# A change to a kernel

A Trainium2 kernel in raw Bass. Each change is traced through the code before it is run; then its result is given, and at the end why.

## The inputs

From the reference program:

~~~python
D_MODEL = 1024
BATCH = 1
SEQ = 256
DEPTH = 2
GRID_W = 64
CTX_LEN = 256
D_INNER = 2 * D_MODEL
SSD_WIDTH = D_INNER // 2
SSD_HEAD_DIM = 64
SSD_HEADS = SSD_WIDTH // SSD_HEAD_DIM
SSD_GROUPS = 2
SSD_STATE = 128
SSD_TAPS = 5
SSD_CHUNK = 128
CONF_WIDTH = D_INNER // 4
CONF_TAPS = 31
SC_WIDTH = D_INNER // 4
SC_TAPS = 3
D_FF = 2816
N_MOD = 9
MACARON_WEIGHT = 0.5
EPS = 1e-6
GN = SSD_GROUPS * SSD_STATE
XBC_WIDTH = SSD_WIDTH + 2 * GN
SSD_IN = XBC_WIDTH + 2 * SSD_HEADS
IN_WIDTH = SSD_IN + SSD_WIDTH + 2 * CONF_WIDTH + 3 * SC_WIDTH
kernel_name = "hybrid_ssd_conformer_shortconv_dit_block"
_drawn_inputs = setup_inputs
def setup_inputs(seed: int = 0) -> dict:
    key = jax.random.key(seed)
    ks = iter(jax.random.split(key, 32))
    nrm = lambda shape, s: jax.random.normal(next(ks), shape, jnp.float32) * s
    L = DEPTH
    dt0 = jnp.exp(jax.random.uniform(next(ks), (L, 2, SSD_HEADS), jnp.float32, np.log(1e-3), np.log(1e-1)))
    return {
        'x': nrm((BATCH, SEQ, D_MODEL), 1.0),
        'c': nrm((BATCH, D_MODEL), 1.0),
        'ctx': nrm((BATCH, CTX_LEN, D_MODEL), 1.0),
        'c_ctx': nrm((D_MODEL,), 1.0),
        'w_mod': nrm((L, D_MODEL, N_MOD * D_MODEL), D_MODEL ** -0.5),
        'b_mod': nrm((L, N_MOD * D_MODEL), 0.02),
        'norm_pre': 1.0 + nrm((L, 3, D_MODEL), 0.05),
        'norm_post': 1.0 + nrm((L, 3, D_MODEL), 0.05),
        'ffn_w_gate': nrm((L, 2, D_MODEL, D_FF), D_MODEL ** -0.5),
        'ffn_w_up': nrm((L, 2, D_MODEL, D_FF), D_MODEL ** -0.5),
        'ffn_w_down': nrm((L, 2, D_FF, D_MODEL), D_FF ** -0.5),
        'w_in': nrm((L, D_MODEL, IN_WIDTH), D_MODEL ** -0.5),
        'ssd_conv_w': nrm((L, SSD_TAPS, XBC_WIDTH), SSD_TAPS ** -0.5),
        'ssd_conv_b': nrm((L, XBC_WIDTH), 0.02),
        'ssd_dt_bias': dt0 + jnp.log(-jnp.expm1(-dt0)),
        'ssd_a_log': jnp.log(jax.random.uniform(next(ks), (L, 2, SSD_HEADS), jnp.float32, 1.0, 16.0)),
        'ssd_d': 1.0 + nrm((L, SSD_HEADS), 0.1),
        'ssd_norm': 1.0 + nrm((L, SSD_WIDTH), 0.05),
        'conf_conv_w': nrm((L, CONF_TAPS, CONF_WIDTH), CONF_TAPS ** -0.5),
        'conf_conv_b': nrm((L, CONF_WIDTH), 0.02),
        'conf_ln_g': 1.0 + nrm((L, CONF_WIDTH), 0.05),
        'conf_ln_b': nrm((L, CONF_WIDTH), 0.02),
        'sc_conv_w': nrm((L, SC_TAPS, SC_WIDTH), SC_TAPS ** -0.5),
        'sc_conv_b': nrm((L, SC_WIDTH), 0.02),
        'w_out': nrm((L, D_INNER, D_MODEL), D_INNER ** -0.5),
    }
def setup_inputs(seed=0):
    import zlib
    import numpy as np
    out = dict(_drawn_inputs(seed))
    spreads = {}
    factors = {'ssd_conv_b': 7.398,
     'ssd_d': 6.263,
     'ssd_norm': 3.129,
     'conf_conv_b': 8.0,
     'conf_ln_g': 5.852,
     'conf_ln_b': 35.163,
     'sc_conv_b': 7.854,
     'ctx': 4.19}
    for name, (base, spread) in spreads.items():
        noise = np.random.default_rng([zlib.crc32(name.encode()), seed]).standard_normal(out[name].shape)
        drawn = base * np.exp(spread * noise) if base else spread * noise
        out[name] = jnp.asarray(drawn.astype(out[name].dtype))
    for name, factor in factors.items():
        out[name] = (out[name] * factor).astype(out[name].dtype)
    return out
~~~

## The kernel

This version passes the check below. Parts that the changes do not touch are left out, as marked.

~~~python
from contextlib import ExitStack
import concourse.bass as bass
from concourse import mybir
F32 = mybir.dt.float32
F32R = mybir.dt.float32r
ALU = mybir.AluOpType
ACT = mybir.ActivationFunctionType
P = 128
CTX = 256
TOK = 512
TT = TOK // P
GRID = 64
# ... lines 13 to 17 left out
        self.sem, self.base, self.count = sem, 0, 0
    def inc(self, n=1):
        self.count += n
        return self.sem
    def at(self, k):
        return k + self.base if not isinstance(k, int) or k > 0 else self.base
# ... lines 24 to 34 left out
def r32(ap):
    return ap.bitcast(F32)
def panel_src(w, k0, kn, c0):
    return w[k0 * P:(k0 + kn) * P, bass.ds(c0, 2 * P)].rearrange("(k p) n -> p k n", p=P)
def load_panel(K, sp, slot, src, kn):
    sp.dma_start(K.raw[:, slot, 0:kn, :], src).then_inc(K.raw_full[slot].inc(16), 16)
def weight_hi(K, act, panel_k, slot, half, kn, nth):
    act.wait_ge(K.raw_full[slot].sem, K.raw_full[slot].landed(panel_k))
    act.wait_ge(K.half_done.sem, K.half_done.at(nth - 1))
    ins = K.nc.scalar.activation(K.wh[:, half, 0:kn, :], K.raw[:, slot, 0:kn, half * P:half * P + P],
                                 ACT.Copy)
    ins.then_inc(K.hi_done.inc(), 1)
def weight_lo(K, dve, slot, half, kn, nth):
    dve.wait_ge(K.hi_done.sem, K.hi_done.at(nth + 1))
# ... lines 49 to 54 stand in the diff
    for half in range(2):
        ins = K.nc.scalar.activation(K.wh[:, half, :, :], K.raw[:, 0, :, half * P:half * P + P], ACT.Copy)
        ins.then_inc(K.hi_done.inc(), 1)
def split_ahead_dve(K, dve):
    for half in range(2):
        dve.wait_ge(K.hi_done.sem, K.hi_done.own(1 - half))
# ... lines 61 to 69 stand in the diff
        h, l = xh(k)[:, t0:t0 + tn], xl(k)[:, t0:t0 + tn]
        K.nc.tensor.matmul(bank[:, 0:tn], K.wh[:, half, k, :], h, start=first and k == 0, stop=False)
        K.nc.tensor.matmul(bank[:, 0:tn], K.wh[:, half, k, :], l, start=False, stop=False)
        ins = K.nc.tensor.matmul(bank[:, 0:tn], K.wl[:, half, k, :], h, start=False, stop=last and k == kn - 1)
        if after_k and k < kn - 1:
            after_k(k)
    ins.then_inc(K.half_done.inc(), 1)
def product_first_pair(K, pe, banks, uh, ul, tok):
    t0, tn = tok
    behind = 3
    pe.wait_ge(K.lo_done.sem, K.lo_done.at(2))
    for step in range(8 + behind):
        for half, k in ((0, step), (1, step - behind)):
# ... lines 83 to 97 left out
    ins = K.nc.scalar.activation(K.mod_split[:, 0], K.raw_mod[:, :, parity * P:parity * P + P], ACT.Copy)
# ... lines 99 to 101 left out
    ins = K.nc.vector.tensor_tensor(K.mod_split[:, 1], K.raw_mod[:, :, parity * P:parity * P + P],
                                    r32(K.mod_split[:, 0]), ALU.subtract)
# ... lines 104 to 113 left out
        ins = K.nc.tensor.matmul(out, cond, split[:, :, k, :], start=h == group_h and k == 0, stop=True, skip_group_check=True)
    ins.then_inc(K.mod_mm.inc(), 1)
def mod_rows_dve(K, dve, h, group):
# ... lines 117 to 122 left out
    K.nc.vector.tensor_tensor(rows, rows, parts[:, 1], ALU.add).then_inc(K.mod_row.inc(), 1)
# ... lines 124 to 127 left out
        ins = K.nc.tensor.transpose(K.bank[7][:, t * P:t * P + P], K.rows[:, t * P:t * P + P], K.ident[:, :])
    ins.then_inc(K.mod_fold.inc(), 1)
def mod_out_dve(K, dve, layer, q, panels, group):
# ... lines 131 to 133 left out
    bias = K.par[:, layer, 0, q:q + 2 * panels].rearrange("p (j t) -> p t j", t=2)
    for t in range(2):
        ins = K.nc.vector.tensor_tensor(out[:, t], turned[:, t, :, 0:2], bias[:, t].unsqueeze(2).to_broadcast([P, panels, 2]), ALU.add)
# ... lines 137 to 139 left out
        ins = K.nc.vector.tensor_tensor(out[:, t], out[:, t], turned[:, t, :, 2:4], ALU.add)
# ... lines 141 to 143 left out
        ins = K.nc.tensor.matmul(K.bank[5][:, t:t + 1], src[:, t * P:t * P + P], K.ones[:, 0:1],
                                 start=first and t == 0, stop=last, skip_group_check=True)
    ins.then_inc(K.stat_done.inc(), 1)
def pair_sums_dve(K, dve, squares, tok, i, nth):
    a, b = squares[:, 2 * i, 0:tok[1]], squares[:, 2 * i + 1, 0:tok[1]]
    dve.wait_ge(K.square_ready.sem, K.square_ready.at(8 * nth + 2 * i + 2))
    K.nc.vector.tensor_tensor(a, a, b, ALU.add).then_inc(K.pair_ready.inc(), 1)
def pair_sums_pe(K, pe, squares, tok, nth):
    for i in range(4):
        pe.wait_ge(K.pair_ready.sem, K.pair_ready.at(4 * nth + i + 1))
        sums_pe(K, pe, squares[:, 2 * i, :], tok, i == 0, i == 3)
def rstd_dve(K, dve, tok, width, stats, nth):
    n = tok[1] // P
    dve.wait_ge(K.stat_done.sem, K.stat_done.at(stats))
    ins = K.nc.vector.tensor_scalar(K.ms[:, 0:n], K.bank[5][:, 0:n], 1.0 / width, EPS, ALU.mult, ALU.add)
# ... lines 159 to 161 left out
    dve.wait_ge(K.rstd_ready.sem, K.rstd_ready.at(nth))
    ins = K.nc.vector.tensor_tensor(
        K.diag[:, 0:n, :], K.ident[:, :].unsqueeze(1).to_broadcast([P, n, P]),
        K.rstd[:, 0:n].unsqueeze(2).to_broadcast([P, n, P]), ALU.mult)
    ins.then_inc(K.diag_ready.inc(), 1)
def rstd_act(K, act, tok, nth):
    n = tok[1] // P
    act.wait_ge(K.ms_ready.sem, K.ms_ready.at(nth))
    K.nc.scalar.activation(K.rstd[:, 0:n], K.ms[:, 0:n], ACT.Sqrt).then_inc(K.rstd_ready.inc(), 1)
def rstd_pe(K, pe, tok, nth):
    n = tok[1]
    pe.wait_ge(K.diag_ready.sem, K.diag_ready.at(nth))
    ins = K.nc.tensor.matmul(K.bank[6][:, 0:n], K.ones[:, :],
                             K.diag[:, 0:n // P, :].rearrange("p t n -> p (t n)"), start=True, stop=True)
# ... lines 176 to 181 left out
        ins = K.nc.scalar.activation(squares[:, j, 0:tn], K.res[:, j, t0:t0 + tn], ACT.Square)
# ... lines 183 to 191 left out
def prenorm_act(K, act, layer, which, tok, un_buf, uh):
    t0, tn = tok
    for j in range(8):
        un = un_buf[:, j % 2, :]
        act.wait_ge(K.un_ready.sem, K.un_ready.at(j + 1))
        for s in range(2):
            if s * CTX >= t0:
                a = s * CTX - t0
                ins = K.nc.scalar.activation(un[:, a:a + CTX], un[:, a:a + CTX], ACT.Identity, scale=K.gain[:, j, s:s + 1],
                                             bias=K.mod[:, layer, 24 * which + j, s:s + 1])
# ... lines 202 to 204 left out
def prenorm_dve(K, dve, layer, which, tok, un_buf, uh, ul):
# ... lines 206 to 209 left out
        ins = nc.vector.tensor_tensor(un_buf[:, j % 2, 0:tn], K.res[:, j, t0:t0 + tn], K.bank[6][:, 0:tn], ALU.mult)
        ins.then_inc(K.un_ready.inc(), 1)
    scale = K.mod[:, layer, 8 * (3 * which + 1):8 * (3 * which + 2), :]
    nc.vector.tensor_scalar(K.gain[:, :, :], scale, 1.0, None, ALU.add).then_inc(K.dve_step.inc(), 1)
    dve.wait_ge(K.dve_step.sem, K.dve_step.own())
    g = K.par[:, layer, 0, 72 + 8 * which:80 + 8 * which].unsqueeze(2).to_broadcast([P, 8, 2])
    nc.vector.tensor_tensor(K.gain[:, :, :], K.gain[:, :, :], g, ALU.mult).then_inc(K.dve_step.inc(), 1)
# ... lines 217 to 222 left out
        ins = nc.vector.tensor_tensor(ul[:, j, t0:t0 + tn], un_buf[:, j % 2, 0:tn], r32(uh[:, j, t0:t0 + tn]), ALU.subtract)
        ins.then_inc(K.ul_ready.inc(), 1)
def post_gain_dve(K, dve, layer, which, weight):
# ... lines 226 to 228 left out
    nc.vector.tensor_scalar(K.pgain[:, :, :], gate, weight, None, ALU.mult).then_inc(K.dve_step.inc(), 1)
    dve.wait_ge(K.dve_step.sem, K.dve_step.own())
    g = K.par[:, layer, 0, 96 + 8 * which:104 + 8 * which].unsqueeze(2).to_broadcast([P, 8, 2])
    nc.vector.tensor_tensor(K.pgain[:, :, :], K.pgain[:, :, :], g, ALU.mult).then_inc(K.pgain_ready.inc(), 1)
# ... lines 233 to 242 left out
def post_tile_dve(K, dve, j, tok):
# ... lines 244 to 246 left out
    total, more = K.sq[:, 0, 0:tok[1]], K.sq[:, 1, 0:tok[1]]
    K.nc.vector.tensor_tensor(total, total, more, ALU.add).then_inc(K.sq_added.inc(), 1)
POOL_TILES = 5
def residual_dve(K, dve, tok, y, stats, nth, norm_follows, norms_before):
    t0, tn = tok
    def normed(tiles):
        for j in tiles:
            K.nc.vector.tensor_tensor(y[:, j, 0:tn], y[:, j, 0:tn], K.bank[6][:, 0:tn], ALU.mult).then_inc(K.yr_ready.inc(), 1)
    def add(tiles):
# ... lines 256 to 264 left out
    dve.wait_ge(K.rb_ready.sem, K.rb_ready.at(nth))
# ... lines 266 to 277 left out
        ins = K.nc.gpsimd.tensor_tensor(K.res[:, j, t0:t0 + tn], K.res[:, j, t0:t0 + tn], y[:, j, 0:tn], ALU.add)
# ... lines 279 to 286 left out
        ins = K.nc.scalar.activation(y[:, j, 0:tn], K.res[:, j, t0:t0 + tn], ACT.Square)
# ... lines 288 to 295 left out
class OutProduct:
    def __init__(self, K, w, parts, order, xh, xl, tok, xtok, y, halves, panels, stats, norms, norm_follows, gain, mods=0,
                 mod_h=0, mod_layer=0, mod_q=0):
        self.K, self.w, self.parts, self.xh, self.xl, self.tok, self.xtok, self.y = K, w, parts, xh, xl, tok, xtok, y
# ... lines 300 to 306 left out
        self.first = [p == min(q for q in range(len(order)) if order[q][0] == order[p][0]) for p in range(len(order))]
        self.last = [p == max(q for q in range(len(order)) if order[q][0] == order[p][0]) for p in range(len(order))]
    def src(self, p):
        pair, part = self.order[p]
        return panel_src(self.w, self.kstart[part], self.parts[part], 2 * P * pair), self.parts[part]
    def sp(self, sp, following):
        K = self.K
        for p in range(self.n_panels):
            if p < self.mods // 2:
                load_mod(K, sp, K.w_mod[self.mod_layer], self.mod_q + 2 * p, self.mod_h // 2 + p)
            if p + 2 < self.n_panels:
                src, kn = self.src(p + 2)
            elif p + 2 - self.n_panels < len(following):
                src, kn = following[p + 2 - self.n_panels]
# ... lines 321 to 325 left out
        K, n = self.K, 0
# ... lines 327 to 352 left out
        K = self.K
# ... lines 354 to 370 left out
        K = self.K
# ... lines 372 to 392 left out
def feed_forward(K, layer, which, tok, mod_layer, mod_q, mods_loop, mods_down, following):
# ... lines 394 to 400 left out
    with ExitStack() as mem:
# ... lines 402 to 421 left out
        def _(sp):
            def next_panels(i, gate, up):
                sp.wait_ge(K.lo_done.sem, K.lo_done.at(4 * i + 2))
# ... lines 425 to 427 left out
                sp.wait_ge(K.lo_done.sem, K.lo_done.at(4 * i + 4))
# ... lines 429 to 543 left out
CHUNKS = 2
class ScanPlan:
    def __init__(self, last):
# ... lines 547 to 552 stand in the diff
        return u % 2, 2 * seq + n // 8 % CHUNKS, 4 * (u // 2)
    def unit_steps(self):
        steps, at = [], 0
        for seq in self.seqs:
            at += CHUNKS + 1 + len(self.states[seq])
            for c in range(CHUNKS if self.with_y[seq] else 0):
# ... lines 559 to 562 left out
    def prev(seq, c, d):
        first = c == 0 if d == 0 else c == 1
# ... lines 565 to 567 left out
XBC_T, Z_T, GRP_T = 12, 8, 4
# ... lines 569 to 573 left out
HALVES = [(kind, 2 * pair + half) for kind, pair in
# ... lines 575 to 581 left out
NH = len(HALVES)
FIRST_VALUE = [HALVES.index(("value", t)) for t in range(0, GRP_T, 2)]
XBC_AT = HALVES.index(("xbc", 0))
DT_AT = 6
SCAN_AT = XBC_AT + XBC_T + 2
TAPS_XBC, TAPS_DT, TAPS_SCAN = (1, 1), (8, 8), (3, 3)
SCAN_LEAD = 2
Z_AT = HALVES.index(("z", 0))
# ... lines 590 to 599 left out
DECAYS = 4
def mix_in(K, M, layer, last, following):
    nc = K.nc
    plan = ScanPlan(last)
    part = LATENT if last else FULL
    p0, pn = part
    steps_per_half = 2 if last else 4
    with ExitStack() as mem:
        def sb(name, shape, dt=F32):
            return mem.enter_context(nc.sbuf_tensor(f"{name}_{layer}", shape, dt))
# ... lines 610 to 612 left out
        spc = sb("sc_pad_ctx", [P, 2, CTX + 2])
        spx = sb("sc_pad_x", [P, 2, TOK - CTX + 2 * GRID])
        gate = sb("gate", [P, 2, TOK])
        with ExitStack() as early:
            def sb_early(name, shape, dt=F32):
                return early.enter_context(nc.sbuf_tensor(f"{name}_{layer}", shape, dt))
# ... lines 619 to 636 left out
        btm = sb("b_tm", [P, CHUNKS, 2 * P])
# ... lines 638 to 647 left out
        fm = lambda tile, t: M.xbc[:, tile, t * P:t * P + P]
        state = {"init": init, "mid": mid}
        @block.sync
        def _(sp):
            src = K.w_in[layer][:, DT0:DT0 + 32].rearrange("(k p) n -> p k n", p=P)
            sp.dma_start(wdt[:, :, :], src).then_inc(K.dtw_in.inc(16), 16)
            steps = plan.unit_steps()
# ... lines 655 to 661 stand in the diff
                    sp.dma_start(cum_rows[:, :], cumt[:, :]).then_inc(K.cumt_saved.inc(16), 16)
                    sp.wait_ge(K.cumt_saved.sem, K.cumt_saved.at(16))
                done = steps_per_half * (2 * p + 2 - SCAN_AT) if 2 * p + 2 < Z_AT else len(steps) + steps[-1]
                while 2 * p >= DT_AT + 8 and asked < len(steps) and (asked < DECAYS or steps[asked - DECAYS] < done):
                    d, t, h = plan.unit(asked)
# ... lines 667 to 670 left out
                    slot = asked % DECAYS
                    sp.dma_start(e[:, slot, :, :].rearrange("p h l -> p (h l)"), rows).then_inc(K.decay_in[slot].inc(16), 16)
                    asked += 1
        @block.gpsimd
# ... lines 675 to 682 stand in the diff
                    pool.wait_ge(K.xd_ready.sem, K.xd_ready.at(4 * turns))
                    pool.wait_ge(K.state_mm.sem, K.state_mm.at(states))
                    for g in range(2):
                        heads = slice(GH * g, GH * g + GH)
# ... lines 687 to 692 stand in the diff
                pe.wait_ge(K.cum_read.sem, K.cum_read.at(1))
                pe.wait_ge(K.xbc_out.sem, K.xbc_out.at(XBC_T))
                turns = states = units = offs = gs = 0
                for seq in plan.seqs:
                    for c in range(CHUNKS):
                        t = 2 * seq + c
# ... lines 699 to 712 left out
                    pe.wait_ge(K.b_ready.sem, K.b_ready.at(turns))
                    for c, d in plan.states[seq]:
# ... lines 715 to 721 stand in the diff
                        yield
                    pe.wait_ge(K.st_ready.sem, K.st_ready.at(states))
                    if not plan.with_y[seq]:
                        continue
                    pe.wait_ge(K.xd_ready.sem, K.xd_ready.at(4 * turns))
                    for c in range(CHUNKS):
                        t = 2 * seq + c
                        entering = [d for d in range(2) if plan.prev(seq, c, d)]
# ... lines 730 to 771 left out
            def scan_step(k):
                if k % 2 == 0 and k // 2 < steps_per_half:
                    next(scan, None)
            for n, (kind, tile) in enumerate(HALVES):
# ... lines 776 to 779 left out
                if n == Z_AT:
                    for _ in scan:
                        pass
                if n == 0:
                    product_first_pair(K, pe, K.bank, uh, ul, part)
# ... lines 785 to 791 stand in the diff
                        for x, w in ((uh, wdh), (ul, wdh), (uh, wdl)):
                            ins = nc.tensor.matmul(K.bank[4][0:32, :], w[:, k, :], x[:, k, :],
                                                   start=k == 0 and w is wdh and x is uh, stop=k == 7 and w is wdl)
# ... lines 795 to 822 left out
        def _(act):
            flat = lambda ap: ap.rearrange("p t d h -> p (t d h)")
            def scan_steps():
                turns = units = 0
                for seq in plan.seqs:
                    yield
                    for c in range(CHUNKS):
                        act.wait_ge(K.b_turned.sem, K.b_turned.at(turns + 1))
                        nc.scalar.activation(btm[:, c, :], K.bank[7][:, 0:2 * P], ACT.Copy).then_inc(K.b_ready.inc(), 1)
# ... lines 832 to 836 left out
                    for c in range(CHUNKS):
                        t = 2 * seq + c
                        yield
                        for u in range(8):
                            slot = (units + u) % DECAYS
                            rows_in = K.decay_in[slot]
                            act.wait_ge(rows_in.sem, rows_in.landed((units + u) // DECAYS + 1))
                            for i in range(4):
                                h = 4 * (u // 2) + i
                                ins = nc.scalar.activation(e[:, slot, i, :], e[:, slot, i, :], ACT.Relu, scale=-1.0,
                                                           bias=cum[:, u % 2, t, h:h + 1])
                            ins.then_inc(K.act_step.inc(), 1)
                            act.wait_ge(K.act_step.sem, K.act_step.own())
                            nc.scalar.activation(e[:, slot, :, :], e[:, slot, :, :], ACT.Exp, scale=-1.0).then_inc(K.e_ready.inc(), 1)
# ... lines 851 to 856 left out
            for n in range(NH + 2):
# ... lines 858 to 862 left out
                if n >= 2:
# ... lines 864 to 877 left out
                    elif kind == "xbc":
# ... lines 879 to 881 left out
                        nc.scalar.activation(acc[:, tile % 2, :], bank[:, :], ACT.Identity, scale=par[:, 2, 24 + tile:25 + tile],
                                             bias=par[:, 2, 60 + tile:61 + tile])
# ... lines 884 to 886 left out
                if XBC_AT + 3 <= n < XBC_AT + XBC_T + 3:
                    tile = n - 3 - XBC_AT
                    act.wait_ge(K.xbc_conv.sem, K.xbc_conv.at(tile + 1))
                    nc.scalar.activation(M.xbc[:, tile, :], acc[:, tile % 2, :], ACT.Silu).then_inc(K.xbc_out.inc(), 1)
# ... lines 891 to 927 left out
        def _(dve):
            V = nc.vector
            flat = lambda ap: ap.rearrange("p t d h -> p (t d h)")
            def scan_steps():
                dve.wait_ge(K.xbc_out.sem, K.xbc_out.at(XBC_T))
                turns = states = units = offs = gs = 0
                for seq in plan.seqs:
# ... lines 935 to 945 left out
                    for c, d in plan.states[seq]:
                        prev = plan.prev(seq, c, d)
                        target = mid if (c == 0) == (d == 0) else init
                        if prev:
                            dve.wait_ge(K.decay_ready.sem, K.decay_ready.at(1))
                            dve.wait_ge(K.st_ready.sem, K.st_ready.own())
                            ins = V.tensor_tensor(target[:, d, :, :], state[prev][:, d, :, :], bh(etot[:, 2 * seq + c, d, :], HEADS), ALU.mult)
                            ins.then_inc(K.dve_step.inc(), 1)
                            dve.wait_ge(K.dve_step.sem, K.dve_step.own())
# ... lines 955 to 961 stand in the diff
                    if not plan.with_y[seq]:
                        continue
                    for c in range(CHUNKS):
                        t = 2 * seq + c
                        entering = [d for d in range(2) if plan.prev(seq, c, d)]
                        def gated(g):
                            dve.wait_ge(K.y_turned.sem, K.y_turned.at(gs + g + 1))
                            for i in range(4):
                                ins = V.scalar_tensor_tensor(fm(4 * g + i, t), fm(4 * g + i, t), K.dskip[:, layer, 4 * g + i:4 * g + i + 1],
                                                             K.bank[7][:, i * P:i * P + P], ALU.mult, ALU.add)
                            ins.then_inc(K.g_ready.inc(), 1)
                        def within(g):
# ... lines 974 to 977 left out
                            V.tensor_tensor(y, y, K.bank[4 + g][:, :], ALU.add).then_inc(K.ytm_ready.inc(), 1)
# ... lines 979 to 985 left out
                        for u in range(8):
# ... lines 987 to 992 left out
                            if u // 2 % 2 < len(entering) and u % 2 == 1:
                                d = entering[u // 2 % 2]
                                y = ytm[:, GH * g:GH * g + GH, :]
                                first = u // 2 % 2 == 0
# ... lines 997 to 1002 left out
                                if not first:
                                    dve.wait_ge(K.off_used.sem, K.off_used.own())
                                    V.tensor_tensor(y, y, tmp[:, :, :], ALU.add).then_inc(K.dve_step.inc(), 1)
# ... lines 1006 to 1013 left out
                        units += 8
                        gs += 2
# ... lines 1016 to 1027 stand in the diff
                for t in (2 * pair, 2 * pair + 1):
# ... lines 1029 to 1034 stand in the diff
            conv = [(pair, k) for pair in range(GRP_T // 2) for k in range(CONF_TAPS)]
            def conf_next(n):
                if conv and n > FIRST_VALUE[conv[0][0]] + 2:
                    pair, k = conv.pop(0)
                    if k == 0:
# ... lines 1040 to 1046 stand in the diff
                    ins = nc.vector.tensor_tensor(wdl[:, :, :], wdt[:, :, :], r32(wdh[:, :, :]), ALU.subtract)
                    ins.then_inc(K.dtw_ready.inc(), 1)
                    dve.wait_ge(K.pads_zero.sem, K.pads_zero.at(4))
                if n >= 2:
# ... lines 1051 to 1057 left out
                    if kind in ("value", "sc_h"):
                        dve.wait_ge(K.act_read.sem, K.act_read.at(reads(n - 4, "act")))
                        g = gate[:, tile % 2, :]
                        if kind == "value":
                            rows = cpad[:, tile % 2]
                            src, g = (v[:, 0:pn].rearrange("p (r c) -> p r c", c=GRID) for v in (bank, g))
# ... lines 1064 to 1069 left out
                            ins = nc.vector.tensor_tensor(rows[:, p0 // GRID:, CONF_HALO:CONF_HALO + GRID], src, g, ALU.mult)
                        else:
                            if not last:
                                ins = nc.vector.tensor_tensor(spc[:, tile % 2, 1:1 + CTX], bank[:, 0:CTX], g[:, 0:CTX], ALU.mult)
                                ins.then_inc(K.dve_step.inc(), 1)
                            ins = nc.vector.tensor_tensor(spx[:, tile % 2, GRID:GRID + CTX], bank[:, CTX - p0:TOK - p0],
                                                          g[:, CTX - p0:TOK - p0], ALU.mult)
                        ins.then_inc(K.dve_read.inc(), 1)
                    elif kind == "sc_b":
# ... lines 1079 to 1086 stand in the diff
                        ins.then_inc(K.dve_read.inc(), 1)
                if n == DT_AT + 2:
                    dve.wait_ge(K.dt_raw.sem, K.dt_raw.at(1))
                    bias = K.dtb[:, layer, :].unsqueeze(1).to_broadcast([P, TT, 32])
                    ins = nc.vector.tensor_tensor(M.dt[:, :, :], K.bank[4][:, 0:P].rearrange("p (t h) -> p t h", t=TT), bias, ALU.add)
                    ins.then_inc(K.dt_out.inc(), 1)
                if n == DT_AT + 3:
                    dve.wait_ge(K.dt_out.sem, K.dt_out.own())
                    raw = M.dt[:, :, :].rearrange("p t h -> p (t h)")
                    V.scalar_tensor_tensor(flat(t_abs[:]), raw, -1.0, raw, ALU.mult, ALU.max).then_inc(K.dt_abs.inc(), 1)
                    dve.wait_ge(K.dt_exp.sem, K.dt_exp.at(1))
                    V.tensor_scalar(flat(t_u[:]), flat(t_e[:]), 1.0, None, ALU.add).then_inc(K.dt_u.inc(), 1)
                    dve.wait_ge(K.dt_u.sem, K.dt_u.own())
                    V.tensor_scalar(flat(t_d[:]), flat(t_u[:]), -1.0, None, ALU.add).then_inc(K.dve_step.inc(), 1)
                    dve.wait_ge(K.dve_step.sem, K.dve_step.own())
                    V.tensor_scalar(flat(t_z[:]), flat(t_d[:]), 0.0, None, ALU.is_equal).then_inc(K.dve_step.inc(), 1)
                    dve.wait_ge(K.dve_step.sem, K.dve_step.own())
                    V.tensor_tensor(flat(t_d[:]), flat(t_d[:]), flat(t_z[:]), ALU.add).then_inc(K.dve_step.inc(), 1)
                    dve.wait_ge(K.dve_step.sem, K.dve_step.own())
                    V.reciprocal(flat(t_d[:]), flat(t_d[:])).then_inc(K.dve_step.inc(), 1)
                    dve.wait_ge(K.dve_step.sem, K.dve_step.own())
                    V.tensor_tensor(flat(t_d[:]), flat(t_d[:]), flat(t_e[:]), ALU.mult).then_inc(K.dve_step.inc(), 1)
                    dve.wait_ge(K.dve_step.sem, K.dve_step.own())
                    dve.wait_ge(K.dt_ln.sem, K.dt_ln.at(1))
                    V.tensor_tensor(flat(t_ln[:]), flat(t_ln[:]), flat(t_d[:]), ALU.mult).then_inc(K.dve_step.inc(), 1)
                    dve.wait_ge(K.dve_step.sem, K.dve_step.own())
                    V.tensor_tensor(flat(t_z[:]), flat(t_z[:]), flat(t_e[:]), ALU.mult).then_inc(K.dve_step.inc(), 1)
                    dve.wait_ge(K.dve_step.sem, K.dve_step.own())
                    V.tensor_tensor(flat(t_ln[:]), flat(t_ln[:]), flat(t_z[:]), ALU.add).then_inc(K.dve_step.inc(), 1)
# ... lines 1116 to 1123 left out
                if n == DT_AT + 5:
                    dve.wait_ge(K.cum_ready.sem, K.cum_ready.at(1))
                    V.tensor_copy(flat(cum[:]), K.bank[4][:, 0:P]).then_inc(K.dve_step.inc(), 1)
                    dve.wait_ge(K.dve_step.sem, K.dve_step.own())
                    V.tensor_copy(flat(tot[:]), K.bank[4][:, P:2 * P]).then_inc(K.dve_step.inc(), 1)
# ... lines 1129 to 1152 left out
                if n >= 2 and HALVES[n - 2][0] == "z":
# ... lines 1154 to 1157 left out
                    V.tensor_tensor(y, y, gate[:, tile % 2, 0:pn], ALU.mult).then_inc(K.z_used.inc(), 1)
# ... lines 1159 to 1178 left out
def mix_out(K, M, layer, last, following):
    nc = K.nc
    tok = LATENT if last else FULL
    t0, tn = tok
    with ExitStack() as mem:
        def sb(name, shape, dt=F32):
            return mem.enter_context(nc.sbuf_tensor(f"{name}_{layer}", shape, dt))
        xh, xl = sb("out_xh", [P, 16, TOK], F32R), sb("out_xl", [P, 16, TOK], F32R)
# ... lines 1187 to 1207 left out
        def _(act):
            for i in range(8):
                nc.scalar.activation(xh[:, 8 + i, t0:t0 + tn], conv(i), ACT.Copy).then_inc(K.xh_ready.inc(), 1)
# ... lines 1211 to 1225 left out
        def _(dve):
            def normed(j):
                z = M.xbc[:, j, t0:t0 + tn]
                nc.vector.tensor_tensor(z, z, K.bank[6][:, 0:tn], ALU.mult).then_inc(K.yn_ready.inc(), 1)
# ... lines 1230 to 1252 left out
def mixer(K, layer, last, following):
    nc = K.nc
    M = Kern()
    with ExitStack() as mem:
        def sb(name, shape, dt=F32):
            return mem.enter_context(nc.sbuf_tensor(f"{name}_{layer}", shape, dt))
        M.xbc = sb("xbc", [P, XBC_T, TOK])
        M.yc, M.ys = sb("yc", [P, GRP_T, TOK]), sb("ys", [P, GRP_T, TOK])
        M.dt = sb("dt_raw", [P, TT, 32])
# ... lines 1262 to 1266 left out
    I = K.inputs
# ... lines 1268 to 1283 left out
def opening(K, following):
    nc, I = K.nc, K.inputs
    L = K.layers
    with ExitStack() as mem:
# ... lines 1288 to 1292 left out
        K.rows = mem.enter_context(nc.sbuf_tensor("mod_rows", [P, 2 * P], F32))
        block = mem.enter_context(nc.Block(no_gpsimd_drain=True))
        x_tiles = [I["ctx"][0, t * P:(t + 1) * P, :] for t in range(2)] + [I["x"][0, t * P:(t + 1) * P, :] for t in range(2)]
# ... lines 1296 to 1300 left out
        def _(sp):
            sp.dma_start(cr[0:8, :], I["c_ctx"].rearrange("(a p) -> a p", p=P)).then_inc(K.cond_in.inc(16), 16)
            sp.dma_start(cr[8:16, :], I["c"][0].rearrange("(a p) -> a p", p=P)).then_inc(K.cond_in.inc(16), 16)
            for pack, row, src in param_rows(K, 0)[1::2]:
                sp.dma_start(pr[row:row + src.shape[0], pack, :], src).then_inc(K.params_in.inc(16), 16)
            for n in range(2):
                load_panel(K, sp, n, panel_src(K.w_mod[0], 0, 8, 2 * P * n), 8)
            for n in range(6):
                src = panel_src(K.w_mod[0], 0, 8, 2 * P * (n + 2))
                sp.dma_start(stage[:, n, :, :], src).then_inc(K.stage_full[n].inc(16), 16)
            for layer in range(1, L):
                for pack, row, src in param_rows(K, layer):
                    dst = pr[row:row + src.shape[0], layer * PACKS + pack, :]
                    sp.dma_start(dst, src).then_inc(K.params_late.inc(16), 16)
# ... lines 1315 to 1320 left out
            for slot, panel in enumerate(following):
                sp.wait_ge(K.mod_lo.sem, K.mod_lo.at(2 + 2 * slot))
                load_panel(K, sp, slot, *panel)
        @block.gpsimd
        def _(pool):
# ... lines 1326 to 1337 left out
            for d, (step, mult) in enumerate((([[1, P]], -1), (line, 1))):
                select(K.tri[:, d, :], step, 0, mult, ALU.is_ge, 0.0, n).then_inc(K.const_step.inc(), 1)
# ... lines 1340 to 1377 left out
        def _(act):
# ... lines 1379 to 1391 left out
            for pack, row, src in param_rows(K, 0)[0::2]:
                act.dma_start(pr[row:row + src.shape[0], pack, :], src).then_inc(K.params_in.inc(16), 16)
# ... lines 1394 to 1462 left out
def hybrid_block(nc, inputs, out):
    K = Kern()
    K.nc, K.inputs, K.out = nc, inputs, out
    K.layers = inputs["w_mod"].shape[0]
    K.d_ff = inputs["ffn_w_gate"].shape[3]
    K.w_mod, K.w_gate, K.w_up, K.w_down = (inputs[n] for n in ("w_mod", "ffn_w_gate", "ffn_w_up", "ffn_w_down"))
    K.w_in, K.w_out = inputs["w_in"], inputs["w_out"]
    assert inputs["w_mod"].shape[1] == 8 * P and K.d_ff % (2 * P) == 0 and 16 * P < K.d_ff <= 24 * P
    L = K.layers
    with ExitStack() as ctx:
        def sb(name, shape, dt=F32):
            return ctx.enter_context(nc.sbuf_tensor(name, shape, dt))
        K.signals = []
        def signal(name):
            K.signals.append(Signal(ctx.enter_context(nc.semaphore(name))))
            return K.signals[-1]
        K.a_exp = signal("a_exp")
        K.act_read = signal("act_read")
        K.act_step = signal("act_step")
        K.b_ready = signal("b_ready")
        K.b_turned = signal("b_turned")
        K.cb_mm = signal("cb_mm")
        K.cb_ready = signal("cb_ready")
        K.cent_ready = signal("cent_ready")
        K.cond_in = signal("cond_in")
        K.cond_ready = signal("cond_ready")
        K.const_step = signal("const_step")
        K.conv_done = signal("conv_done")
        K.cum_read = signal("cum_read")
        K.cum_ready = signal("cum_ready")
        K.decay_ready = signal("decay_ready")
        K.diag_ready = signal("diag_ready")
        K.cumt_mm = signal("cumt_mm")
        K.cumt_out = signal("cumt_out")
        K.cumt_saved = signal("cumt_saved")
        K.decay_in = [signal(f"decay_in{n}") for n in range(DECAYS)]
        K.dt_abs = signal("dt_abs")
        K.dt_exp = signal("dt_exp")
        K.dt_ln = signal("dt_ln")
        K.dt_out = signal("dt_out")
        K.dt_mm = signal("dt_mm")
        K.dt_rows = signal("dt_rows")
        K.dt_raw = signal("dt_raw")
        K.dt_ready = signal("dt_ready")
        K.dt_u = signal("dt_u")
        K.dtw_hi = signal("dtw_hi")
        K.dtw_in = signal("dtw_in")
        K.dtw_ready = signal("dtw_ready")
        K.dve_read = signal("dve_read")
        K.dve_step = signal("dve_step")
        K.e_ready = signal("e_ready")
        K.g_ready = signal("g_ready")
        K.half_done = signal("half_done")
        K.hh_done = signal("hh_done")
# ... lines 1517 to 1522 stand in the diff
        K.mod_evac = signal("mod_evac")
        K.mod_fold = signal("mod_fold")
        K.mod_hi_done = signal("mod_hi_done")
        K.mod_lo = signal("mod_lo")
        K.mod_mm = signal("mod_mm")
        K.mod_row = signal("mod_row")
        K.mod_row_hi = signal("mod_row_hi")
        K.ms_ready = signal("ms_ready")
        K.off_mm = signal("off_mm")
# ... lines 1532 to 1596 left out
        for layer in range(L):
            last = layer == L - 1
# ... lines 1599 to 1621 left out
~~~

## The check

Each version is built for the chip and then run in the instruction-level simulator with its race detector on. The run must end, and the outputs must be finite and agree with the reference within bounds. A version can fail by a data race, a semaphore race, a deadlock, NaN or inf, wrong values, a read of memory that it has not written, or a refusal by the build. The simulator fills memory that was never written with NaN and refuses most reads of bytes that still belong to an earlier tile.

## Change 1, to the kernel above

~~~diff
--- before.py
+++ after.py
@@ -49,6 +49,11 @@
     ins = K.nc.vector.tensor_tensor(K.wl[:, half, 0:kn, :], K.raw[:, slot, 0:kn, half * P:half * P + P],
                                     r32(K.wh[:, half, 0:kn, :]), ALU.subtract)
     ins.then_inc(K.lo_done.inc(), 1)
+def weight_lo_pool(K, pool, slot, half, kn, nth):
+    pool.wait_ge(K.hi_done.sem, K.hi_done.at(nth + 1))
+    ins = K.nc.gpsimd.tensor_tensor(K.wl[:, half, 0:kn, :], K.raw[:, slot, 0:kn, half * P:half * P + P],
+                                    r32(K.wh[:, half, 0:kn, :]), ALU.subtract)
+    ins.then_inc(K.lo_pool.inc(), 1)
 def split_ahead_act(K, act):
     act.wait_ge(K.raw_full[0].sem, K.raw_full[0].own())
     act.wait_ge(K.half_done.sem, K.half_done.own())
@@ -61,9 +66,9 @@
         ins = K.nc.vector.tensor_tensor(K.wl[:, half, :, :], K.raw[:, 0, :, half * P:half * P + P],
                                         r32(K.wh[:, half, :, :]), ALU.subtract)
         ins.then_inc(K.lo_done.inc(), 1)
-def product_half(K, pe, bank, half, kn, xh, xl, tok, first, last, nth, ready=None, after_k=None):
+def product_half(K, pe, bank, half, kn, xh, xl, tok, first, last, nth, ready=None, after_k=None, low=None):
     t0, tn = tok
-    pe.wait_ge(K.lo_done.sem, K.lo_done.at(nth + 1))
+    pe.wait_ge(*(low or (K.lo_done.sem, K.lo_done.at(nth + 1))))
     for k in range(kn):
         if ready:
             pe.wait_ge(ready[0].sem, ready[0].at(ready[1] + k + 1))
@@ -547,6 +552,12 @@
         self.seqs = (0, 1)
         self.with_y = {0: not last, 1: True}
         self.states = {0: [(0, 0), (1, 0), (1, 1), (0, 1)], 1: [(0, 0), (1, 1)]}
+        self.lo_on_dve = tuple(range(SCAN_AT + 1, SCAN_AT + 9)) if last else (SCAN_AT + 1, SCAN_AT + 2, SCAN_AT + 8, SCAN_AT + 9)
+    def low_there(self, K, n):
+        on_dve = [i for i in range(n + 1) if i < 2 or i in self.lo_on_dve]
+        if n in on_dve:
+            return K.lo_done.sem, K.lo_done.at(len(on_dve))
+        return K.lo_pool.sem, K.lo_pool.at(n + 1 - len(on_dve))
     def unit(self, n):
         seq = [s for s in self.seqs if self.with_y[s]][n // (8 * CHUNKS)]
         u = n % 8
@@ -655,7 +666,8 @@
             asked = 0
             for p in range(NH // 2):
                 panel = w_in_panel(K, layer, p + 2) if p + 2 < NH // 2 else following[p + 2 - NH // 2]
-                sp.wait_ge(K.lo_done.sem, K.lo_done.at(2 * p + 2))
+                sp.wait_ge(*plan.low_there(K, 2 * p))
+                sp.wait_ge(*plan.low_there(K, 2 * p + 1))
                 load_panel(K, sp, p % 2, *panel)
                 if 2 * p == DT_AT + 8:
                     sp.wait_ge(K.cumt_out.sem, K.cumt_out.at(1))
@@ -675,8 +687,15 @@
         def _(pool):
             for pad in (cpad, spc, spx, bpad):
                 nc.gpsimd.memset(pad[:], 0.0).then_inc(K.pads_zero.inc(), 1)
+            for n in range(2, SCAN_AT + 1):
+                if n not in plan.lo_on_dve:
+                    weight_lo_pool(K, pool, n // 2 % 2, n % 2, 8, n)
             turns = states = 0
             for seq in plan.seqs:
+                if seq:
+                    for n in range(SCAN_AT + 1, plan.lo_on_dve[-1]):
+                        if n not in plan.lo_on_dve:
+                            weight_lo_pool(K, pool, n // 2 % 2, n % 2, 8, n)
                 turns += CHUNKS
                 for c, d in plan.states[seq]:
                     pool.wait_ge(K.decay_ready.sem, K.decay_ready.at(1))
@@ -687,6 +706,8 @@
                         ins = nc.gpsimd.tensor_tensor(xw[:, heads, :], xd[:, c, d, heads, :], bh(dec[:, 2 * seq + c, d, heads], GH), ALU.mult)
                         ins.then_inc(K.xw_ready.inc(), 1)
                     states += 1
+            for n in range(plan.lo_on_dve[-1] + 1, NH):
+                weight_lo_pool(K, pool, n // 2 % 2, n % 2, 8, n)
         @block.tensor
         def _(pe):
             def scan_steps():
@@ -715,7 +736,7 @@
                         pe.wait_ge(K.st_ready.sem, K.st_ready.at(states))
                         for g in range(2):
                             pe.wait_ge(K.xw_ready.sem, K.xw_ready.at(2 * states + g + 1))
-                            ins = nc.tensor.matmul(K.bank[2 + g][:, :], btm[:, c, g * P:g * P + P],
+                            ins = nc.tensor.matmul(K.bank[4 + g][:, :], btm[:, c, g * P:g * P + P],
                                                    xw[:, GH * g:GH * g + GH, :].rearrange("p h n -> p (h n)"), start=True, stop=True)
                         ins.then_inc(K.state_mm.inc(), 1)
                         states += 1
@@ -785,7 +806,7 @@
                 elif n > 1:
                     product_half(K, pe, K.bank[n % 2], n % 2, 8, lambda k: uh[:, k, :], lambda k: ul[:, k, :],
                                  FULL if kind == "xbc" else part, True, True, n, None,
-                                 scan_step if SCAN_AT <= n < Z_AT else None)
+                                 scan_step if SCAN_AT <= n < Z_AT else None, plan.low_there(K, n))
                 if n == DT_AT - 1:
                     pe.wait_ge(K.dtw_ready.sem, K.dtw_ready.at(1))
                     for k in range(8):
@@ -955,7 +976,7 @@
                         dve.wait_ge(K.state_mm.sem, K.state_mm.at(states + 1))
                         for g in range(2):
                             half = target[:, d, GH * g:GH * g + GH, :].rearrange("p h n -> p (h n)")
-                            ins = V.tensor_tensor(half, half, K.bank[2 + g][:, :], ALU.add) if prev else V.tensor_copy(half, K.bank[2 + g][:, :])
+                            ins = V.tensor_tensor(half, half, K.bank[4 + g][:, :], ALU.add) if prev else V.tensor_copy(half, K.bank[4 + g][:, :])
                         ins.then_inc(K.st_ready.inc(), 1)
                         states += 1
                         yield
@@ -1016,12 +1037,12 @@
             scan = scan_steps()
             def taps(tensors, steps, signal=None):
                 for k in steps:
-                    for i, (out, src, weights, bias) in enumerate(tensors):
+                    for i, (out, total, src, weights, bias) in enumerate(tensors):
                         if k == 0:
-                            ins = nc.vector.tensor_scalar(out, src(k), weights(k), bias, ALU.mult, ALU.add)
+                            ins = nc.vector.tensor_scalar(total, src(k), weights(k), bias, ALU.mult, ALU.add)
                         else:
                             dve.wait_ge(K.dve_step.sem, K.dve_step.own(len(tensors) - 1 - (i if signal else 0)))
-                            ins = nc.vector.scalar_tensor_tensor(out, src(k), weights(k), out, ALU.mult, ALU.add)
+                            ins = nc.vector.scalar_tensor_tensor(out if signal else total, src(k), weights(k), total, ALU.mult, ALU.add)
                         ins.then_inc((signal or K.dve_step).inc(), 1)
             def conf_taps(pair, k):
                 tensors = []
@@ -1029,6 +1050,7 @@
                     weights = lambda k, t=t: par[:, 1, 4 * k + t:4 * k + t + 1]
                     bias = par[:, 2, 72 + t:73 + t]
                     tensors.append((conf[:, t, p0:p0 + pn].rearrange("p (r c) -> p r c", c=GRID),
+                                    K.bank[2 + t % 2][:, 0:pn].rearrange("p (r c) -> p r c", c=GRID),
                                     lambda k, t=t: cpad[:, t % 2, p0 // GRID:, k:k + GRID], weights, bias))
                 taps(tensors, [k], K.conv_done if k == CONF_TAPS - 1 else None)
             prenorm_dve(K, dve, layer, 1, FULL, acc, uh, ul)
@@ -1040,7 +1062,7 @@
                         dve.wait_ge(K.dve_read.sem, K.dve_read.own())
                     conf_taps(pair, k)
             for n in range(NH + 2):
-                if 2 <= n < NH:
+                if n in plan.lo_on_dve:
                     weight_lo(K, dve, n // 2 % 2, n % 2, 8, n)
                 if n == 2:
                     dve.wait_ge(K.dtw_hi.sem, K.dtw_hi.at(1))
@@ -1079,8 +1101,8 @@
                         j, buf = tile, tile % 2
                         dve.wait_ge(K.dve_read.sem, K.dve_read.own())
                         weights, bias = lambda k: par[:, 2, 84 + 4 * k + j:85 + 4 * k + j], par[:, 2, 96 + j:97 + j]
-                        ctx = (M.ys[:, j, 0:CTX], lambda k: spc[:, buf, k:k + CTX], weights, bias)
-                        lat = (M.ys[:, j, CTX:TOK], lambda k: spx[:, buf, k * GRID:k * GRID + CTX], weights, bias)
+                        ctx = (M.ys[:, j, 0:CTX], M.ys[:, j, 0:CTX], lambda k: spc[:, buf, k:k + CTX], weights, bias)
+                        lat = (M.ys[:, j, CTX:TOK], M.ys[:, j, CTX:TOK], lambda k: spx[:, buf, k * GRID:k * GRID + CTX], weights, bias)
                         taps([lat] if last else [ctx, lat], range(SC_TAPS))
                         dve.wait_ge(K.dve_step.sem, K.dve_step.own())
                         ins = nc.vector.tensor_tensor(M.ys[:, j, p0:p0 + pn], M.ys[:, j, p0:p0 + pn], bank[:, 0:pn], ALU.mult)
@@ -1517,6 +1539,7 @@
         K.hi_done = signal("hi_done")
         K.hl_done = signal("hl_done")
         K.ln_ready = signal("ln_ready")
+        K.lo_pool = signal("lo_pool")
         K.lo_done = signal("lo_done")
         K.m_ready = signal("m_ready")
         K.mean_ready = signal("mean_ready")
~~~

### Trace

1. The diff, in order.
- `weight_lo_pool` is added: Pool reads `raw` and `wh`, writes `wl`, and increments the new `lo_pool`.
- `product_half` gains `low`, a replacement for its `lo_done` wait.
- `ScanPlan` gains `lo_on_dve` and `low_there`.
- SP's single `lo_done` wait becomes two `low_there` waits before `load_panel`.
- Pool runs low splits before, between and after its `xw` work.
- State matmuls and their DVE readers move from banks 2/3 to 4/5.
- `taps` splits `out` from `total`. The conformer total moves to banks 2/3, and short-conv tuples repeat the same buffer.
- The DVE loop splits only `n in plan.lo_on_dve`.
- Signal `lo_pool` is created.

2. Are the `low_there` counts right? Let S be SCAN_AT. Halves 0 and 1 stay on DVE, as `product_first_pair` waits `lo_done.at(2)`. For n=2, `on_dve` is [0,1], so the wait is `lo_pool.at(1)`, Pool's first increment. For n=S the wait is `lo_pool.at(S-1)`, and Pool has run 2..S, which is S-1 increments. In a non-last layer n=S+1 gives `lo_done.at(3)`, and n=S+3 has four on DVE, so `lo_pool.at(S)`. Pool's next half is S+3. For n=S+10, six are on DVE and the wait is `lo_pool.at(S+5)`: S-1, plus S+3..S+7, plus one. The counts agree. In the last layer S+1..S+8 are on DVE, the middle Pool loop is empty, and S+9 waits `lo_pool.at(S)`. That agrees as well.

3. Could Pool overwrite `wl` while PE reads it? `weight_lo_pool` waits `hi_done.at(nth + 1)`, and ACT issued that after `half_done.at(nth - 1)`, so product nth-2, the previous user of the half, is complete. The next `wh` write waits for product nth, which itself waited for the low split. `raw[slot]` is reloaded only after SP has waited for both halves. Reading both counters matters where the pair straddles engines, as S+2 (DVE) and S+3 (Pool) do; the two separate waits cover it. Each counter is incremented by one engine. The operands are SBUF and partition-local, so Pool's lack of PSUM access, stated in the Trainium skill's GPSIMD page, is not hit, nor is the hazard between Q7 cores.

4. Does Pool's order make a cycle in a non-last layer? Pool finishes S, then four seq-0 `xw` turns. Turn s waits `state_mm.at(s)`. PE runs four scan steps per half: `k % 2 == 0`, k=0,2,4,6. `unit_steps` counts 2+1+4=7 steps through the seq-0 states, so PE passes them during S and S+1. Their low splits need only earlier Pool work or DVE. PE first needs Pool's S+3 after twelve steps. Pool is then free to go on.

5. The second gate: Pool runs S+3..S+7 before the seq-1 `xw`. Half S+7 needs `hi_done`, hence products through S+5. Even with only eight steps per chunk, PE reaches the seq-1 states near step 7+16+3=26, in half S+6, where product S+5 has been issued. Longer chunks put it later. DVE owns S+8 and S+9, so PE can advance while Pool serves `xw`. Pool's S+10 is needed after forty steps. The exact chunk length is in left-out lines, but 26 to 40 leaves room.

6. Last layer: two steps per half. Seq 0 has no y, so the state work is 7+5=12 steps, over by about S+6. Pool's S+9 is needed after eighteen. DVE covers all between. For the decay loads, SP waits on a half PE can reach without those later loads, so no cycle closes through SP.

7. Are banks 4/5 free for states? Before the scan, PE waits `cum_read.at(1)` while DVE copies `cum` and `tot` from bank 4; the increment is in left-out lines. Then each state matmul waits `st_ready.at(states)`, incremented after DVE reads both banks. Before y work, PE waits `st_ready` again, so within-chunk products cannot overwrite unread states. Going into seq 1, DVE's `within` reads `K.bank[4 + g]` and increments `ytm_ready`; y transposes depend on that result, and `gated` waits `y_turned`. Their exact PE wait is left out. The printed dependence gives no overlap.

8. Are banks 2/3 free for conformer totals? Printed scan lines use banks 4/5 and 7; products use 0/1, and dt and cum use 4. Placement of `off_mm` and `cb_mm` is left out. No printed PE access remains in 2/3 during the mixer input, so no PSUM collision is shown.

9. Is the PSUM accumulation legal and ordered? At k=0, `tensor_scalar` writes `total` fully from SBUF and bias. At k=1..29, `scalar_tensor_tensor` has one SBUF tensor and one PSUM tensor, within the limit in the Trainium skill's PSUM page of one PSUM tensor input. Output is fp32, 2 KiB for pn=512: one bank each. For i=0, `own(1)` leaves only the other tile's step outstanding; after i=0 increments, `own(1)` for i=1 likewise covers its previous tap. At k=30 the `conv_done` increment does not raise `dve_step`, so i=1 uses `own(0)`. The last tap reads PSUM and writes `conf` in SBUF. Pair 1 restarts with a full overwrite, behind DVE's wait for `dve_read.own()` at k=0.

10. Does the short convolution change? `out` and `total` are identical there, and no signal is passed, so every tap writes `M.ys` as before.

11. Which waits left with the removed DVE splits? DVE lost its wait on `hi_done`, and PE lost the implied DVE progress of `lo_done`. Printed evacuation code waits explicitly: `act_read.at(reads(n - 4, "act"))` before reading `gate`. The bank-release waits on PE are left out. `wdl` has `dtw_ready`, and pads have `pads_zero`, whose memsets precede Pool's splits. No printed consumer depends on the lost waits.

12. Weighing: no step reached a fault. The riskiest new access is the seq-1 state matmul into 4/5 after `within` reads; `ytm_ready` and the transposes behind `y_turned` order it as far as printed, while `st_ready` closes the reverse direction. Residual doubt is in left-out bank assignments and waits. The forecast is a pass.

Verdict before the run: it passes the check (chance of passing: 73 in 100).

### Result

The version passed the check. It also gave the right result on a Trainium2 chip.

## Why change 1 passed

A near version failed with a semaphore race:

~~~text
SemaphoreRace: DVE (I-6513) increments semaphore 144:lo_done from 87 to 88 and is not ordered after PE (I-4730)'s wait for it >= 87, which can be met by Pool (I-4144) (incremented it to 87) and also by this update: on hardware the wait may pass after either.
~~~

From that version to this one (the hunks that bear on the fault; one other is left out):

~~~diff
--- before.py
+++ after.py
@@ -54,5 +54,5 @@
     ins = K.nc.gpsimd.tensor_tensor(K.wl[:, half, 0:kn, :], K.raw[:, slot, 0:kn, half * P:half * P + P],
                                     r32(K.wh[:, half, 0:kn, :]), ALU.subtract)
-    ins.then_inc(K.lo_done.inc(), 1)
+    ins.then_inc(K.lo_pool.inc(), 1)
 def split_ahead_act(K, act):
     act.wait_ge(K.raw_full[0].sem, K.raw_full[0].own())
@@ -67,7 +67,7 @@
                                         r32(K.wh[:, half, :, :]), ALU.subtract)
         ins.then_inc(K.lo_done.inc(), 1)
-def product_half(K, pe, bank, half, kn, xh, xl, tok, first, last, nth, ready=None, after_k=None):
+def product_half(K, pe, bank, half, kn, xh, xl, tok, first, last, nth, ready=None, after_k=None, low=None):
     t0, tn = tok
-    pe.wait_ge(K.lo_done.sem, K.lo_done.at(nth + 1))
+    pe.wait_ge(*(low or (K.lo_done.sem, K.lo_done.at(nth + 1))))
     for k in range(kn):
         if ready:
@@ -554,4 +554,9 @@
         self.states = {0: [(0, 0), (1, 0), (1, 1), (0, 1)], 1: [(0, 0), (1, 1)]}
         self.lo_on_dve = tuple(range(SCAN_AT + 1, SCAN_AT + 9)) if last else (SCAN_AT + 1, SCAN_AT + 2, SCAN_AT + 8, SCAN_AT + 9)
+    def low_there(self, K, n):
+        on_dve = [i for i in range(n + 1) if i < 2 or i in self.lo_on_dve]
+        if n in on_dve:
+            return K.lo_done.sem, K.lo_done.at(len(on_dve))
+        return K.lo_pool.sem, K.lo_pool.at(n + 1 - len(on_dve))
     def unit(self, n):
         seq = [s for s in self.seqs if self.with_y[s]][n // (8 * CHUNKS)]
@@ -662,5 +667,6 @@
             for p in range(NH // 2):
                 panel = w_in_panel(K, layer, p + 2) if p + 2 < NH // 2 else following[p + 2 - NH // 2]
-                sp.wait_ge(K.lo_done.sem, K.lo_done.at(2 * p + 2))
+                sp.wait_ge(*plan.low_there(K, 2 * p))
+                sp.wait_ge(*plan.low_there(K, 2 * p + 1))
                 load_panel(K, sp, p % 2, *panel)
                 if 2 * p == DT_AT + 8:
@@ -801,5 +807,5 @@
                     product_half(K, pe, K.bank[n % 2], n % 2, 8, lambda k: uh[:, k, :], lambda k: ul[:, k, :],
                                  FULL if kind == "xbc" else part, True, True, n, None,
-                                 scan_step if SCAN_AT <= n < Z_AT else None)
+                                 scan_step if SCAN_AT <= n < Z_AT else None, plan.low_there(K, n))
                 if n == DT_AT - 1:
                     pe.wait_ge(K.dtw_ready.sem, K.dtw_ready.at(1))
~~~

The place most easily broken is the count PE trusts before it reads `wl`, because two engines now make the low parts.

Besides its raw panel, `weight_hi` for half n waits only for `half_done.at(nth - 1)`, which covers products through n-2. So DVE may split a half before Pool has split the one just ahead of it. This is possible where Pool's half meets DVE's at `SCAN_AT` with `SCAN_AT + 1`.

On one counter either increment could come first. The near version's message shows exactly that: PE's wait for `lo_done` >= 87 can be met by Pool's increment to 87 and also by DVE's, from 87 to 88. PE could then pass with Pool's `wl` half unwritten. The half concerned is likely the one at this boundary; the message does not say.

Here `ins.then_inc(K.lo_pool.inc(), 1)` gives Pool its own counter. `low_there` sends each wait to the engine that makes that half, and counts that engine's halves in its program order. SP waits for both halves through it before reloading `raw`.

The rule, where every increment is 1 as here: a wait is safe if each increment that it does not count is ordered after the wait or after the increments that the wait counts.

The trace in hindsight. The forecast was right. Step 3 decided it: "Each counter is incremented by one engine", with the counts of step 2; both recount correctly. It gave the fact in one sentence without tracing that DVE's split can overtake Pool's.

Step 5 rested on chunk lengths in left-out lines, and step 6's remark on decay loads was a guess. Steps 7 and 8 rested on left-out bank assignments and waits. The run ended without a bank conflict or deadlock being reported, which settles those doubts for the simulator. The chip run gave the right result.

To carry over. When part of a series of splits moves to a second engine, check that each wait's counter is raised by only the engine that makes that item, or that every increment the wait does not count is ordered after the wait or after those it counts, and recount the targets where the series changes engine.
